# A change to a kernel

A Trainium2 kernel in Tile for eight cores. Each change is traced through the code before it is run; then its result is given, and at the end why.

## The inputs

From the reference program:

~~~python
D_MODEL = 1024
BATCH = 1
SEQ = 512
DEPTH = 1
NSA_HEADS = 8
NSA_KV_HEADS = 2
HEAD_DIM = 64
NSA_WIDTH = NSA_HEADS * HEAD_DIM
KV_WIDTH = NSA_KV_HEADS * HEAD_DIM
POOL_WIDTH = D_MODEL - NSA_WIDTH
POOL_GROUPS = 4
POOL_GROUP_DIM = POOL_WIDTH // POOL_GROUPS
POOL_WINDOWS = (2, 4, 8, 16)
N_GATES = 3 * NSA_HEADS
IN_WIDTH = NSA_WIDTH + 6 * KV_WIDTH + N_GATES + POOL_WIDTH
CMP_BLOCK = 32
CMP_STRIDE = 16
CMP_HIDDEN = 256
SLC_BLOCK = 64
SLC_COUNT = 16
WINDOW = 512
Q_BLOCK = 128
NEG = -1e30
FORCE = 1e6
N_BUCKETS = 32
MAX_DISTANCE = 128
PEER_HEADS = 8
PEER_KEYS = 128
PEER_EXPERTS = PEER_KEYS * PEER_KEYS
PEER_QDIM = 256
PEER_TOPK = 16
TOKEN_CHUNK = 128
ALPHA = (2 * DEPTH) ** 0.25
BETA = (8 * DEPTH) ** -0.25
LN_EPS = 1e-5
kernel_name = "nsa_pool_peer_hybrid_deepnorm"
_drawn_inputs = setup_float32
def setup_float32(seed: int = 0) -> dict:
    key = jax.random.key(0)
    ks = jax.random.split(key, 24)
    nrm = jax.random.normal
    L, D = DEPTH, D_MODEL
    f = CMP_BLOCK * HEAD_DIM
    return {
        "x": nrm(ks[0], (BATCH, SEQ, D), jnp.float32),
        "w_in": nrm(ks[1], (L, D, IN_WIDTH), jnp.float32) * D ** -0.5,
        "rel_table": nrm(ks[2], (N_BUCKETS, NSA_HEADS), jnp.float32) * 0.5,
        "cmp_pe_k": nrm(ks[3], (L, CMP_BLOCK, HEAD_DIM), jnp.float32) * 0.1,
        "cmp_pe_v": nrm(ks[4], (L, CMP_BLOCK, HEAD_DIM), jnp.float32) * 0.1,
        "cmp_k_w1": nrm(ks[5], (L, f, CMP_HIDDEN), jnp.float32) * f ** -0.5,
        "cmp_k_w2": nrm(ks[6], (L, CMP_HIDDEN, HEAD_DIM), jnp.float32) * CMP_HIDDEN ** -0.5,
        "cmp_v_w1": nrm(ks[7], (L, f, CMP_HIDDEN), jnp.float32) * f ** -0.5,
        "cmp_v_w2": nrm(ks[8], (L, CMP_HIDDEN, HEAD_DIM), jnp.float32) * CMP_HIDDEN ** -0.5,
        "pool_w": nrm(ks[9], (L, POOL_GROUPS, POOL_GROUP_DIM, POOL_GROUP_DIM), jnp.float32) * POOL_GROUP_DIM ** -0.5,
        "pool_scale": 1.0 + 0.02 * nrm(ks[10], (L, POOL_WIDTH), jnp.float32),
        "w_out": nrm(ks[11], (L, D, D), jnp.float32) * (D ** -0.5) * BETA,
        "ln1_g": 1.0 + 0.02 * nrm(ks[12], (L, D), jnp.float32),
        "ln1_b": 0.02 * nrm(ks[13], (L, D), jnp.float32),
        "peer_wq": nrm(ks[14], (L, D, PEER_HEADS * PEER_QDIM), jnp.float32) * D ** -0.5,
        "peer_subkeys": nrm(ks[15], (L, 2, PEER_KEYS, PEER_QDIM // 2), jnp.float32) * (PEER_QDIM // 2) ** -0.5,
        "peer_u": nrm(ks[16], (L, PEER_EXPERTS, D), jnp.float32) * D ** -0.5,
        "peer_v": nrm(ks[17], (L, PEER_EXPERTS, D), jnp.float32) * BETA,
        "ln2_g": 1.0 + 0.02 * nrm(ks[18], (L, D), jnp.float32),
        "ln2_b": 0.02 * nrm(ks[19], (L, D), jnp.float32),
    }
def setup_float32(seed=0):
    import zlib
    import numpy as np
    out = dict(_drawn_inputs(seed))
    spreads = {}
    factors = {'cmp_pe_k': 16.272, 'pool_scale': 2.671, 'ln2_g': 8.469, 'ln2_b': 8.28}
    for name, (base, spread) in spreads.items():
        noise = np.random.default_rng([zlib.crc32(name.encode()), seed]).standard_normal(out[name].shape)
        drawn = base * np.exp(spread * noise) if base else spread * noise
        out[name] = __import__('jax').numpy.asarray(drawn.astype(out[name].dtype))
    for name, factor in factors.items():
        out[name] = (out[name] * factor).astype(out[name].dtype)
    return out
def setup_inputs():
    return {k: jnp.asarray(v).astype(jnp.bfloat16) for k, v in setup_float32(0).items()}
~~~

## The kernel

This version passes the check below. Parts that the changes do not touch are left out, as marked.

~~~python
import math
import numpy as np
import ml_dtypes
from concourse import mybir
import concourse.bass as bass
AF = mybir.ActivationFunctionType
ALU = mybir.AluOpType
AX = mybir.AxisListType
BF = mybir.dt.bfloat16
# ... lines 10 to 16 stand in the diff
ALPHA = 2.0 ** 0.25
EPS = 1e-5
WINDOWS = (2, 4, 8, 16)
RECTS = ((0, 1, 16), (1, 1, 8), (2, 2, 5), (4, 4, 3), (8, 8, 1))
NCAND = sum(na * nb for _, na, nb in RECTS)
def input_shard_spec():
    return {
        "rel_table": (None, CORES),
        "cmp_k_w1": (None, None, QUAD),
        "cmp_v_w1": (None, None, QUAD),
        "cmp_k_w2": (None, QUAD, None),
        "cmp_v_w2": (None, QUAD, None),
        "pool_scale": (None, CORES),
        "peer_wq": (None, None, CORES),
        "peer_u": (None, CORES, None),
        "peer_v": (None, CORES, None),
    }
def _bias_onehot():
    m = np.arange(1024)
    d = 511 - m
    dd = np.maximum(d, 0)
    large = 16 + (np.log(np.maximum(dd, 1).astype(np.float32) / np.float32(16)) / np.float32(math.log(8.0)) * np.float32(16)).astype(np.int32)
    bucket = np.where(dd < 16, dd, np.minimum(large, 31))
    oh = np.zeros((33, 1024), np.float32)
    for j in range(1024):
        oh[bucket[j] if d[j] >= 0 else 32, j] = 1.0
    return oh.astype(ml_dtypes.bfloat16)
def _pool_band():
    out = np.zeros((4, 128, 3, 128), np.float32)
    for w, win in enumerate(WINDOWS):
        s = np.arange(128)[:, None]
        t = np.arange(128)[None, :]
        inside = (s <= t) & (s > t - win)
        out[w, :, 0, :] = inside / np.minimum(t + 1, win) - (s == t)
        out[w, :, 1, :] = inside / win - (s == t)
        out[w, :, 2, :] = ((s - 128) > t - win) / win
    return out.astype(np.float16)
def kernel(tc, ins, outs):
    nc = tc.nc
    pe, dve, act, pool, sp = nc.tensor, nc.vector, nc.scalar, nc.gpsimd, nc.sync
    x, w_in = ins["x"][0], ins["w_in"][0]
    eye = np.eye(128, dtype=np.float32)
    sums_ = np.tile(np.eye(32, dtype=np.float32), (4, 4))
    qm = np.kron(np.eye(4, dtype=np.float32), np.ones((32, 1), np.float32))
    kvgrp = np.kron(np.eye(2, dtype=np.float32), np.ones((1, 4), np.float32))
    c16 = nc.inline_tensor(eye.astype(np.float16), name="c16")
    cJ = nc.inline_tensor(eye[::-1].astype(ml_dtypes.bfloat16), name="cJ")
    csums = nc.inline_tensor(sums_, name="csums")
    cqm = nc.inline_tensor(qm, name="cqm")
    ckvg = nc.inline_tensor(kvgrp, name="ckvg")
# ... lines 67 to 74 stand in the diff
        tc.add_manual_dep(inst.ins, dep.ins.name, mybir.DependencyInfo(mybir.DependencyClass.Sync, mybir.DependencyReason.DATA), reason="order")
# ... lines 76 to 114 stand in the diff
        pool.dma_start(out=band[:], in_=cband[bass.ds(gpg, 1), :, :, :].rearrange("o p a c -> p (o a) c"))
        poolw = wp.tile([128, 64], BF, name="poolw")
# ... lines 117 to 219 stand in the diff
                for a in range(8):
# ... lines 221 to 226 stand in the diff
            dve.tensor_reduce(g.rearrange("p i c -> p (i c)"), gm[:], axis=AX.X, op=ALU.add)
# ... lines 228 to 234 stand in the diff
                o = pz[:, 128 * n:128 * n + 128]
                pe.matmul(o, vz[:, i, 128:256], band[:, 0 if i == 0 else 1, :], start=True, stop=i == 0)
                if i:
# ... lines 238 to 246 stand in the diff
        iok = wp.tile([128, 4, 128], I32, name="iok")
        pool.iota(iok[:], [[0, 4], [1, 128]], base=0, channel_multiplier=0)
        ioc = wp.tile([128, 2, NCAND], I32, name="ioc")
        off = 0
        for a0, na, nb in RECTS:
            pool.iota(ioc[:, :, off:off + na * nb], [[0, 2], [16, na], [1, nb]], base=16 * a0, channel_multiplier=0)
            off += na * nb
        io16 = wp.tile([128, 2, 16, 32], F16, name="io16")
# ... lines 255 to 337 stand in the diff
                cc.remote_dma_broadcast_einops(crc[:], cat[th][:].rearrange("p (s f) -> p s f", s=8), remote_sem=cc.sems[0], rearrange="R p S f -> S p R f")
                cc.wait_inc(cc.sems[0], 16, acquire=[crc[:]])
            return crc
        def rstd_of(st, tag):
            se = wp.tile([128, 4, 6], F32, name=f"se{tag}")
            dve.tensor_tensor(se[:], st[:].unsqueeze(1).to_broadcast([128, 4, 6]), qmask[:].unsqueeze(2).to_broadcast([128, 4, 6]), op=ALU.mult)
            pst = bank("C", 2, (128, 24))
            pe.matmul(pst[:], sums[:], se[:].rearrange("p q n -> p (q n)"), start=True, stop=True)
            mv = wp.tile([128, 2], F32, name=f"mv{tag}")
            dve.bn_aggr(mv[:], pst[:])
            vr = wp.tile([128, 2], F32, name=f"vr{tag}")
            pool.tensor_scalar(vr[:, 0:1], mv[:, 1:2], EPS, None, op0=ALU.add)
            pool.tensor_tensor(vr[:, 1:2], vr[:, 0:1], mhalf[:], op=ALU.pow)
            return mv[:, 0:1], vr[:, 1:2]
        hT = [None, None]
        hall = [None, None]
        def mix(th, crc):
            pm = bank("A", 3, (128, 256))
            for r in range(8):
                for q in range(4):
                    pe.matmul(pm[32 * q:32 * q + 32, :], crc[:, r, :], wo[:, r, 256 * q:256 * q + 256], start=r == 0, stop=r == 7, tile_position=(0, 32 * q))
            rr = wp.tile([128, 256], F32, name=f"rr{th}")
            dve.scalar_tensor_tensor(rr[:], xq[:, th, :], ALPHA, pm[:], op0=ALU.mult, op1=ALU.add)
            st1 = wp.tile([128, 6], F32, name=f"st1{th}")
            dve.bn_stats(st1[:], rr[:])
            mu, rstd = rstd_of(st1, f"a{th}")
            dve.scalar_tensor_tensor(rr[:], rr[:], mu, gln[:, 0, :], op0=ALU.subtract, op1=ALU.mult)
            nrm = wp.tile([128, 256], F16, name=f"nrm{th}")
            dve.scalar_tensor_tensor(nrm[:], rr[:], rstd, gln[:, 1, :], op0=ALU.mult, op1=ALU.add)
            ptr = bank("B", 2, (128, 2, 128), F16)
            for c in range(2):
                pe.transpose(ptr[:, c, :], nrm[:, 128 * c:128 * c + 128], id16[:])
            hT[th] = wp.tile([128, 8, 32], F16, name=f"hT{th}")
            dve.tensor_copy(hT[th][:].rearrange("p (q c) t -> p c q t", c=2), ptr[:].rearrange("p c (q t) -> p c q t", t=32))
        def share_h(th):
            hall[th] = wp.tile([128, 8, 256], F16, name=f"hall{th}", tag=("xT", "hall1")[th])
            with tc.collective(replica_groups=GROUPS, shared_outs=[hall[th][:]], sems=1) as cc:
# ... lines 375 to 393 stand in the diff
        A = [wp.tile([128, 16, 256], BF, name=f"A{th}") for th in range(2)]
        lT = [None, None]
        lrc = [None, None]
        def gelu_pair(th, ep):
            ps = bank("A", 3, (128, 2, 256))
            for k in range(2):
                e = 2 * ep + k
                for a in range(8):
                    mm = pe.matmul(ps[:, k, :], uT[e // 8][:, e // 4 % 2, a, 128 * (e % 4):128 * (e % 4) + 128], hall[th][:, a, :, :], start=a == 0, stop=a == 7)
            act.activation(A[th][:, 2 * ep:2 * ep + 2, :], ps[:], AF.Gelu)
            return mm
        def query(th):
            qh = wp.tile([128, 2, 256], F16, name=f"qh{th}")
            ps = bank("A", 3, (128, 2, 256))
            for half in range(2):
                for a in range(8):
                    pe.matmul(ps[:, half, :], wq[:, a, 128 * half:128 * half + 128], hall[th][:, a, :, :], start=a == 0, stop=a == 7)
                dve.tensor_copy(qh[:, half, :].rearrange("p (g s a) -> p s g a", g=2, a=16), ps[:, half, :].rearrange("p (s g a) -> p s g a", g=2, a=16))
            return qh
        def scores(th, qh):
            ps = bank("B", 2, (128, 4, 128))
            for half in range(2):
                for g in range(2):
                    pe.matmul(ps[:, 2 * half + g, :], qh[:, half, 128 * g:128 * g + 128], skT[:, half, :], start=True, stop=True)
            return ps
        def route(th, ps):
            top = wp.tile([128, 2, 2, 16], F32, name=f"top{th}")
            spk = tp.tile([128, 4, 128], F32, name="spk", bufs=1)
            dve.scalar_tensor_tensor(spk[:].bitcast(I32), ps[:].bitcast(I32), -128, iok[:], op0=ALU.bitwise_and, op1=ALU.bitwise_or)
            for half in range(2):
                for g in range(2):
                    dve.max(top[:, half, g, 0:8], spk[:, 2 * half + g, :])
                    tmp = tp.tile([128, 128], F32, name="tmpm", bufs=4)
                    dve.match_replace(tmp[:], top[:, half, g, 0:8], spk[:, 2 * half + g, :], -3e38)
                    dve.max(top[:, half, g, 8:16], tmp[:])
            idi = tp.tile([128, 2, 32], I32, name="idi")
            dve.tensor_scalar(idi[:], top[:].rearrange("p a h k -> p a (h k)").bitcast(I32), 127, None, op0=ALU.bitwise_and)
            idm = tp.tile([128, 2, 16, 32], F16, name="idm", bufs=1)
            for l in range(2):
                pool.tensor_copy(idm[:, l].rearrange("p a (h k) -> p a h k", h=2), idi[:, l, :].rearrange("p (h a) -> p a h", h=2).unsqueeze(3).to_broadcast([128, 16, 2, 16]))
            cand = tp.tile([128, 2, NCAND], F32, name="cand", bufs=1)
            off = 0
            for a0, na, nb in RECTS:
                dve.tensor_tensor(
                    cand[:, :, off:off + na * nb].rearrange("p h (a b) -> p h a b", b=nb),
                    top[:, 0, :, a0:a0 + na].unsqueeze(3).to_broadcast([128, 2, na, nb]),
                    top[:, 1, :, 0:nb].unsqueeze(2).to_broadcast([128, 2, na, nb]), op=ALU.add)
                off += na * nb
            cpk = tp.tile([128, 2, NCAND], F32, name="cpk", bufs=1)
            dve.scalar_tensor_tensor(cpk[:].bitcast(I32), cand[:].bitcast(I32), -256, ioc[:], op0=ALU.bitwise_and, op1=ALU.bitwise_or)
            best = tp.tile([128, 2, 16], F32, name="best")
            for g in range(2):
                dve.max(best[:, g, 0:8], cpk[:, g, :])
                tmp = tp.tile([128, NCAND], F32, name="tmpc", bufs=2)
# ... lines 448 to 450 left out
            ge = tp.tile([128, 2, 16], F32, name="ge")
            dve.tensor_tensor(ge[:], best[:], best[:, :, 0:1].to_broadcast([128, 2, 16]), op=ALU.subtract)
            act.activation(ge[:], ge[:], AF.Tanh, scale=0.5)
            gx = tp.tile([128, 2, 16], F32, name="gx")
            dve.tensor_scalar(gx[:], ge[:], -1.0, 1.0, op0=ALU.mult, op1=ALU.add)
            dve.reciprocal(gx[:], gx[:])
            dve.scalar_tensor_tensor(gx[:], ge[:], 1.0, gx[:], op0=ALU.add, op1=ALU.mult)
            rki = tp.tile([128, 2, 32], I32, name="rki")
# ... lines 459 to 461 left out
            rkf = tp.tile([128, 2, 32], F16, name="rkf")
            dve.tensor_copy(rkf[:], rki[:])
            eq = tp.tile([128, 2, 16, 32], F16, name="eq", bufs=1)
            dve.tensor_tensor(eq[:], io16[:], rkf[:].unsqueeze(2).to_broadcast([128, 2, 16, 32]), op=ALU.is_equal)
            dve.tensor_tensor(eq[:], eq[:], idm[:], op=ALU.mult)
            for n in (8, 4, 2):
                dve.tensor_tensor(eq[:, :, 0:n, :], eq[:, :, 0:n, :], eq[:, :, n:2 * n, :], op=ALU.add)
            dve.tensor_tensor(lst[:, :, 0:2, :].rearrange("p h l k -> p l h k"), eq[:, :, 0, :].rearrange("p l (h k) -> p l h k", h=2), eq[:, :, 1, :].rearrange("p l (h k) -> p l h k", h=2), op=ALU.add)
            gs = tp.tile([128, 2], F32, name="gs")
            dve.tensor_reduce(gs[:], gx[:], axis=AX.X, op=ALU.add)
            dve.reciprocal(gs[:], gs[:])
            dve.tensor_tensor(lst[:, :, 2, :], gx[:], gs[:].unsqueeze(2).to_broadcast([128, 2, 16]), op=ALU.mult)
# ... lines 474 to 478 left out
        def lists(th):
            plt = bank("C", 2, (128, 3, 32), F16)
            for l in range(3):
                pe.transpose(plt[:, l, :], lrc[th][:, l].rearrange("p r k -> p (r k)"), id16[0:32, 0:32])
# ... lines 483 to 485 left out
        def gates_of(th, j):
            ts = slice(TP * j, TP * j + TP)
            def bc(l):
                return lT[th][:, l, ts].unsqueeze(1).to_broadcast([128, 128, TP])
# ... lines 490 to 493 left out
            dve.tensor_tensor(oa, oa, bc(2), op=ALU.mult)
            ws = tp.tile([128, 128, TP], BF, name="ws", bufs=2)
            for g in range(TP // 4):
                pw = bank("BC"[g % 2], 2, (128, 4, 128))
                for t in range(4):
                    pe.matmul(pw[:, t, :], ob[:, :, 4 * g + t], oa[:, :, 4 * g + t], start=True, stop=True)
                act.copy(ws[:, :, 4 * g:4 * g + 4].rearrange("p i t -> p t i"), pw[:])
            wr = wp.tile([128, 8, 16, TP], BF, name=f"wr{th}{j}", tag=f"wr{j}")
# ... lines 502 to 505 left out
        def weigh(th, j, e):
            av = A[th][:, e, :].rearrange("p (r j t) -> p r j t", r=8, t=TP)[:, :, j, :]
            dve.tensor_tensor(av, av, wrs[th, j][:, :, e, :], op=ALU.mult)
        with tc.manual_schedule(engines={PE}):
            sc0 = scores(0, query(0))
            gelu_pair(0, 0)
        share_h(1)
        load_u(2)
        load_u(3)
# ... lines 515 to 517 left out
        with tc.manual_schedule(engines={PE, ACT}):
            for step in STEPS:
                if step == "Q1":
                    route(1, scores(1, query(1)))
                elif step[0] == "L":
                    lists(int(step[1]))
                elif step[0] == "W":
# ... lines 525 to 529 left out
                else:
                    mm = gelu_pair(*step)
                    if n >= 4 and n < 12:
                        c = n - 4
                        after(sp.dma_start(out=v[c // 4][:, 2 * (c % 4):2 * (c % 4) + 2, :], in_=vv[:, 2 * c:2 * c + 2, :]), mm)
# ... lines 535 to 539 left out
        def expert_out(th, q, cs):
            nc_ = len(cs)
            ps = bank("A", 3, (128, 2, 256))
            for k, c in enumerate(cs):
                dt_ = 2 * q + c
                for e in range(16):
                    pe.matmul(ps[:, k, :], v[e // 8][:, e % 8, 128 * dt_:128 * dt_ + 128], A[th][:, e, :], start=e == 0, stop=e == 15)
            so = tp.tile([128, 8, 2, 32], F16, name="so", bufs=2)
            act.copy(so[:, :, 0:nc_, :].rearrange("p s k t -> p k s t"), ps[:, 0:nc_, :].rearrange("p k (s t) -> p k s t", s=8))
# ... lines 549 to 553 left out
        def combine(part, py, last=False):
# ... lines 555 to 558 left out
            if last:
                ya = wp.tile([128, 32], F16, name="ya")
                dve.tensor_scalar(ya[:], ht[:, 0, :], ALPHA, None, op0=ALU.mult)
                o = py[32 * q:32 * q + 32, 128 * cs[0]:128 * cs[0] + 128]
                pe.matmul(o, ya[:], id16[:], start=True, stop=False, tile_position=tpos)
                for r in range(8):
                    pe.matmul(o, ro[:, r, 0, :], id16[:], start=False, stop=r == 7, tile_position=tpos)
                return
            rs = tp.tile([128, nc_, 32], F32, name=f"rs{nc_}")
            dve.tensor_reduce(rs[:], ro[:].rearrange("p r k t -> p k t r"), axis=AX.X, op=ALU.add)
            yc = tp.tile([128, nc_, 32], F16, name=f"yc{nc_}")
            dve.scalar_tensor_tensor(yc[:], ht, ALPHA, rs[:], op0=ALU.mult, op1=ALU.add)
            for k, c in enumerate(cs):
                pe.matmul(py[32 * q:32 * q + 32, 128 * c:128 * c + 128], yc[:, k, :], id16[:], start=True, stop=True, tile_position=tpos)
        def finish(th, py):
# ... lines 574 to 577 left out
            dve.scalar_tensor_tensor(yy[:], py[:], mu, gln[:, 2, :], op0=ALU.subtract, op1=ALU.mult)
            yo = wp.tile([128, 256], BF, name=f"yo{th}")
            dve.scalar_tensor_tensor(yo[:], yy[:], rstd, gln[:, 3, :], op0=ALU.mult, op1=ALU.add)
            every = wp.tile([128, 8, 256], BF, name=f"every{th}", tag=("xT", "oab0")[th])
# ... lines 582 to 584 left out
            for q in range(4):
                eng = sp if q % 2 == 0 else act
                eng.dma_start(out=ov[th, q], in_=every[32 * q:32 * q + 32, :, :])
        parts = [(0, q, (0, 1)) for q in range(4)] + [(1, q, (0, 1)) for q in range(3)] + [(1, 3, (0,)), (1, 3, (1,))]
        py = bank("D", 1, (128, 256))
        done = []
        with tc.manual_schedule(engines={PE}):
            for n, part in enumerate(parts):
# ... lines 593 to 595 left out
                if n == 4:
                    finish(0, py)
                    py = bank("D", 1, (128, 256))
            combine(done[-1], py, last=True)
            finish(1, py)
~~~

## The check

Each version is built for the chip and then run in the instruction-level simulator with its race detector on. The run must end, and the outputs must be finite and agree with the reference within bounds. A version can fail by a data race, a semaphore race, a deadlock, NaN or inf, wrong values, a read of memory that it has not written, or a refusal by the build. The simulator fills memory that was never written with NaN and refuses most reads of bytes that still belong to an earlier tile. Tile gives a tile its slot at its first write; tiles of one tag take their slots in the order in which the code first writes them, while other ready work may be reordered; a deadlock over slots is found when the kernel is built.

## Change 1, to the kernel above

~~~diff
--- before.py
+++ after.py
@@ -10,7 +10,7 @@
 F32 = mybir.dt.float32
 F16 = mybir.dt.float16
 I32 = mybir.dt.int32
-PE, ACT = mybir.EngineType.PE, mybir.EngineType.Activation
+PE, ACT, DVE = mybir.EngineType.PE, mybir.EngineType.Activation, mybir.EngineType.DVE
 GROUPS = [list(range(8))]
 CORES = ("core_a", "core_b", "hbm")
 QUAD = ("core_b", "hbm")
@@ -67,8 +67,8 @@
     coh = nc.inline_tensor(_bias_onehot(), name="coh")
     cband = nc.inline_tensor(_pool_band(), name="cband")
     csel = nc.inline_tensor(np.eye(8, dtype=np.float32), name="csel")
+    aid = act.partition_id()
     pid = sp.partition_id()
-    grp = pid // 4
     gid = pool.partition_id()
     gpg = gid // 2
     def after(inst, dep):
@@ -76,39 +76,44 @@
     with tc.sbuf_pool(name="w", bufs=1) as wp, tc.sbuf_pool(name="t", bufs=2) as tp, tc.psum_pool(name="ps", bufs=1) as pp:
         def bank(tag, bufs, shape=(128, 512), dt=F32):
             return pp.tile(list(shape), dt, name=f"ps_{tag}", tag=tag, bufs=bufs)
+        xT = wp.tile([128, 8, 512], BF, name="xT", tag="xT")
+        sp.dma_start_transpose(out=xT[:], in_=x[:, :])
+        early = wp.tile([128, 8192], BF, name="early", tag="uT1")
+        w = early[:, 0:5312].rearrange("p (a c) -> p a c", a=8)
+        w1 = early[:, 5376:7424].rearrange("p (a c) -> p a c", a=32)
+        wv = w_in.rearrange("(a p) c -> p a c", p=128)
+        def wload(eng, dst, src, n):
+            eng.dma_start(out=w[:, :, dst:dst + n], in_=wv[:, :, src])
+        wload(act, 256, bass.ds(512 + (aid // 4) * 64, 64), 64)
+        wload(act, 320, bass.ds(640 + (aid // 4) * 64, 64), 64)
+        act.dma_start(out=w1[0:64, :, :], in_=ins["cmp_k_w1"][0].rearrange("(a p) h -> p a h", p=64))
+        act.dma_start(out=w1[64:128, :, :], in_=ins["cmp_v_w1"][0].rearrange("(a p) h -> p a h", p=64))
+        wload(act, 0, bass.ds(aid * 64, 64), 64)
         tab = wp.tile([33, 1], BF, name="tab")
         dve.memset(tab[:], -1e30)
         oh = wp.tile([33, 1024], BF, name="oh", tag="oh")
         act.dma_start(out=oh[:], in_=coh[:, :])
         act.dma_start(out=tab[0:32, :], in_=ins["rel_table"][:, :])
-        wz = wp.tile([128, 512], BF, name="wz")
-        dve.memset(wz[:], 0.0)
-        xT = wp.tile([128, 8, 512], BF, name="xT", tag="xT")
-        sp.dma_start_transpose(out=xT[:], in_=x[:, :])
-        early = wp.tile([128, 8192], BF, name="early", tag="uT1")
-        w = early[:, 0:5312].rearrange("p (a c) -> p a c", a=8)
-        wv = w_in.rearrange("(a p) c -> p a c", p=128)
-        def wload(dst, src, n):
-            sp.dma_start(out=w[:, :, dst:dst + n], in_=wv[:, :, src])
-        wload(256, bass.ds(512 + grp * 64, 64), 64)
-        wload(320, bass.ds(640 + grp * 64, 64), 64)
-        w1 = early[:, 5376:7424].rearrange("p (a c) -> p a c", a=32)
-        sp.dma_start(out=w1[0:64, :, :], in_=ins["cmp_k_w1"][0].rearrange("(a p) h -> p a h", p=64))
-        sp.dma_start(out=w1[64:128, :, :], in_=ins["cmp_v_w1"][0].rearrange("(a p) h -> p a h", p=64))
-        wload(0, bass.ds(pid * 64, 64), 64)
-        wload(128, bass.ds(768 + grp * 64, 64), 64)
-        wload(192, bass.ds(1024 + grp * 64, 64), 64)
-        wload(384, bass.ds(896 + grp * 64, 64), 64)
-        wload(448, bass.ds(1152 + grp * 64, 64), 64)
-        wload(512, bass.ds(1304 + (pid // 2) * 128, 128), 128)
-        wload(640, slice(1280, 1304), 24)
+        wload(sp, 128, bass.ds(768 + (pid // 4) * 64, 64), 64)
+        wload(sp, 192, bass.ds(1024 + (pid // 4) * 64, 64), 64)
         pe_n = wp.tile([32, 128], BF, name="pe_n")
         act.dma_start(out=pe_n[:, 0:64], in_=ins["cmp_pe_k"][0])
         act.dma_start(out=pe_n[:, 64:128], in_=ins["cmp_pe_v"][0])
+        wload(sp, 384, bass.ds(896 + (pid // 4) * 64, 64), 64)
+        wload(sp, 448, bass.ds(1152 + (pid // 4) * 64, 64), 64)
+        wload(sp, 512, bass.ds(1304 + (pid // 2) * 128, 128), 128)
+        wload(sp, 640, slice(1280, 1304), 24)
+        w2 = wp.tile([128, 64], BF, name="w2")
+        act.dma_start(out=w2[0:64, :], in_=ins["cmp_k_w2"][0])
+        act.dma_start(out=w2[64:128, :], in_=ins["cmp_v_w2"][0])
+        wz = wp.tile([128, 512], BF, name="wz")
+        dve.memset(wz[:], 0.0)
         id16 = wp.tile([128, 128], F16, name="id16")
         pool.dma_start(out=id16[:], in_=c16[:, :])
         jrev = wp.tile([128, 128], BF, name="jrev")
         pool.dma_start(out=jrev[:], in_=cJ[:, :])
+        kvg = wp.tile([128, 8], F32, name="kvg")
+        pool.dma_start(out=kvg[:], in_=ckvg[bass.ds(gid // 4, 1), :].to_broadcast([128, 8]))
         gsel = wp.tile([128, 8], F32, name="gsel")
         pool.dma_start(out=gsel[:], in_=csel[bass.ds(gid, 1), :].to_broadcast([128, 8]))
         band = wp.tile([128, 3, 128], F16, name="band")
@@ -117,103 +122,54 @@
         pool.dma_start(out=poolw[:], in_=ins["pool_w"][0][bass.ds(gpg, 1), :, bass.ds((gid % 2) * 64, 64)].rearrange("o c d -> c (o d)"))
         psc = wp.tile([128, 1], BF, name="psc")
         pool.dma_start(out=psc[64:128, :], in_=ins["pool_scale"][:, :].rearrange("o d -> d o"))
-        w2 = wp.tile([128, 64], BF, name="w2")
-        act.dma_start(out=w2[0:64, :], in_=ins["cmp_k_w2"][0])
-        act.dma_start(out=w2[64:128, :], in_=ins["cmp_v_w2"][0])
-        kvg = wp.tile([128, 8], F32, name="kvg")
-        pool.dma_start(out=kvg[:], in_=ckvg[bass.ds(gid // 4, 1), :].to_broadcast([128, 8]))
-        wo = wp.tile([128, 8, 1024], BF, name="wo", tag="wo")
-        for hf in range(2):
-            sp.dma_start(out=wo[64 * hf:64 * hf + 64, :, :], in_=ins["w_out"][0][512 * hf:512 * hf + 512, :].rearrange("(r p) d -> p r d", p=64))
         sums = wp.tile([128, 128], F32, name="sums")
         pool.dma_start(out=sums[:], in_=csums[:, :])
         qmask = wp.tile([128, 4], F32, name="qmask")
         pool.dma_start(out=qmask[:], in_=cqm[:, :])
-        xq = wp.tile([128, 2, 256], BF, name="xq")
-        gln = wp.tile([128, 4, 256], BF, name="gln")
-        for q in range(4):
-            sl = slice(32 * q, 32 * q + 32)
-            for th in range(2):
-                sp.dma_start(out=xq[sl, th, :], in_=x[bass.ds(256 * th + pid * 32, 32), 256 * q:256 * q + 256])
-        for n, k in enumerate(("ln1_g", "ln1_b", "ln2_g", "ln2_b")):
-            row = ins[k][:, :]
-            act.dma_start(out=gln[:, n, :], in_=bass.AP(row.tensor, row.offset, [[256, 4], [0, 32], [1, 256]]))
-        wq = wp.tile([128, 8, 256], BF, name="wq")
-        sp.dma_start(out=wq[:], in_=ins["peer_wq"][0].rearrange("(a p) c -> p a c", p=128))
-        skT = wp.tile([128, 2, 128], BF, name="skT")
-        uT = [wp.tile([128, 2, 8, 512], BF, name="uT0"), None]
-        def load_u(a):
-            if a == 2:
-                uT[1] = wp.tile([128, 2, 8, 512], BF, name="uT1", tag="uT1")
-            return sp.dma_start_transpose(out=uT[a // 2][:, a % 2], in_=ins["peer_u"][0][a * 512:(a + 1) * 512, :])
-        grow = wp.tile([1, 1024], BF, name="grow", tag="rr")
-        for j in range(2):
-            pg = bank("A", 3)
-            pe.matmul(pg[0:1, :], tab[:], oh[:, 512 * j:512 * j + 512], start=True, stop=True)
-            dve.tensor_copy(grow[:, 512 * j:512 * j + 512], pg[0:1, :])
-        hank = wp.tile([128, 896], BF, name="hank")
-        g0 = grow[0:1, 0:896]
-        act.dma_start(out=hank[:], in_=bass.AP(g0.tensor, g0.offset, [list(g0.ap[0]), [1, 128], [1, 896]]))
-        def warm(n, src, out=None):
+        def warm(n, src):
             pw_ = bank("D", 1)
             for _ in range(n):
                 pe.matmul(pw_[:], src[:, 0:128], src[:, 0:512], start=True, stop=True)
-        warm(14, wz)
+        grow = wp.tile([1, 1024], BF, name="grow")
+        hank = wp.tile([128, 896], BF, name="hank")
         kcv = wp.tile([128, 544], F16, name="kcv")
         qT = wp.tile([128, 512], F16, name="qT")
         kT = wp.tile([128, 512], F16, name="kT")
-        ppe = bank("B", 2, (128, 32), BF)
+        vz = wp.tile([128, 4, 256], F16, name="vz")
+        gate = wp.tile([128, 4, 3], F32, name="gate")
+        cat = [wp.tile([128, 256], F16, name=f"cat{th}") for th in range(2)]
+        psf = wp.tile([128, 1], F32, name="psf")
         idb = wp.tile([32, 32], BF, name="idb")
-        dve.tensor_copy(idb[:], id16[0:32, 0:32])
-        def compress():
+        hid = wp.tile([128, 31], F16, name="hid")
+        hb = wp.tile([128, 1], F32, name="hb")
+        cmine = wp.tile([128, 32], F16, name="cmine")
+        call = wp.tile([128, 8, 32], F16, name="call")
+        lsum = wp.tile([128, 4, 3], F32, name="lsum")
+        kcT = wp.tile([128, 31], F16, name="kcT")
+        vcm = wp.tile([31, 64], F16, name="vcm")
+        pcT = wp.tile([31, 4, 128], F16, name="pcT")
+        dve.memset(cmine[:], 0.0)
+        def project(ps, col, steps):
+            for a in steps:
+                pe.matmul(ps[:], w[:, a, col:col + 128], xT[:, a, :], start=a == 0, stop=a == 7)
+        def compress_hidden():
             ph = bank("C", 2, (128, 33))
             for pos in range(32):
                 for kv in range(2):
                     sl = slice(64 * kv, 64 * kv + 64)
                     pe.matmul(ph[sl, :], w1[sl, pos, :], kcv[sl, pos:pos + 513:16], start=pos == 0, stop=pos == 31)
-            hid = wp.tile([128, 31], F16, name="hid")
-            hb = wp.tile([128, 1], F32, name="hb")
             dve.tensor_copy(hb[:], ph[:, 32:33])
             act.activation(hid[:], ph[:, 0:31], AF.Gelu, bias=hb[:])
+        def compress_out():
             pk = bank("C", 2, (128, 31))
             for kv in range(2):
                 sl = slice(64 * kv, 64 * kv + 64)
                 pe.matmul(pk[sl, :], w2[sl, :], hid[sl, :], start=True, stop=True)
-            cmine = wp.tile([128, 32], F16, name="cmine")
-            dve.memset(cmine[:], 0.0)
             dve.tensor_copy(cmine[:, 0:31], pk[:])
-            call = wp.tile([128, 8, 32], F16, name="call")
             with tc.collective(replica_groups=GROUPS, shared_outs=[call[:]], sems=1) as cc:
                 cc.remote_dma_broadcast_einops(call[:], cmine[:], remote_sem=cc.sems[0], repeat="R p f -> S p R f")
                 cc.wait_inc(cc.sems[0], 16, acquire=[call[:]])
-            for hf in range(2):
-                sp.dma_start_transpose(out=skT[:, hf, :], in_=ins["peer_subkeys"][0][hf])
-            load_u(0)
-            return call
-        for col, dst in ((256, "c"), (0, "q"), (128, "k")):
-            ps = bank("A", 3)
-            for a in range(8):
-                if dst == "q":
-                    for hf in range(2):
-                        pe.matmul(ps[64 * hf:64 * hf + 64, :], w[:, a, 0:64], xT[:, a, :], start=a == 0, stop=a == 7)
-                else:
-                    pe.matmul(ps[:], w[:, a, col:col + 128], xT[:, a, :], start=a == 0, stop=a == 7)
-            if dst == "c":
-                pe.transpose(ppe[:], pe_n[:], idb[:])
-                dve.tensor_copy(kcv[:, 512:544], ppe[:])
-                dve.tensor_copy(kcv[:, 0:512], ps[:])
-                call = compress()
-            elif dst == "q":
-                act.mul(qT[:], ps[:], 0.125)
-            else:
-                dve.tensor_copy(kT[:], ps[:])
-        vz = wp.tile([128, 4, 256], F16, name="vz")
-        gate = wp.tile([128, 4, 3], F32, name="gate")
-        cat = [wp.tile([128, 256], F16, name=f"cat{th}") for th in range(2)]
-        psf = wp.tile([128, 1], F32, name="psf")
-        dve.tensor_copy(psf[64:128, :], psc[64:128, :])
-        def values(th):
-            gts = tp.tile([128, 2, 24], F32, name="gts")
+        def values(th, gts):
             for n in range(2):
                 i = 2 * th + n
                 ps = bank("A", 3)
@@ -221,6 +177,7 @@
                     pe.matmul(ps[:, 0:280], xT[:, a, 128 * i:128 * i + 128], w[:, a, 384:664], start=a == 0, stop=a == 7)
                 dve.tensor_copy(vz[:, i, :], ps[:, 0:256])
                 act.copy(gts[:, n, :], ps[:, 256:280])
+        def gates(th, gts):
             gm = tp.tile([128, 6, 8], F32, name="gm")
             dve.tensor_tensor(gm[:], gts[:].rearrange("p i (c h) -> p (i c) h", h=8), gsel[:].unsqueeze(1).to_broadcast([128, 6, 8]), op=ALU.mult)
             g = gate[:, 2 * th:2 * th + 2, :]
@@ -228,7 +185,7 @@
             act.activation(g, g, AF.Exp, scale=-1.0)
             dve.tensor_scalar(g, g, 1.0, None, op0=ALU.add)
             dve.reciprocal(g, g)
-        def pool_mix(th):
+        def pool_window(th):
             pz = bank("B", 2, (128, 256))
             for n in range(2):
                 i = 2 * th + n
@@ -238,9 +195,179 @@
                     pe.matmul(o, vz[:, i - 1, 128:256], band[:, 2, :], start=False, stop=True)
             yT = tp.tile([128, 256], F16, name="yT")
             dve.tensor_copy(yT[:], pz[:])
+            return yT
+        def pool_out(th, yT):
             pq = bank("B", 2, (128, 256))
             pe.matmul(pq[64:128, :], poolw[:], yT[:], start=True, stop=True)
             act.activation(cat[th][64:128, :], pq[64:128, :], AF.Copy, scale=psf[64:128, :])
+        def compressed_kv():
+            cw = wp.tile([128, 8, 32], F16, name="cw")
+            dve.tensor_tensor(cw[:], call[:], kvg[:].unsqueeze(2).to_broadcast([128, 8, 32]), op=ALU.mult)
+            cs_ = wp.tile([128, 31], F32, name="cs_")
+            dve.tensor_reduce(cs_[:], cw[:, :, 0:31].rearrange("p r n -> p n r"), axis=AX.X, op=ALU.add)
+            dve.tensor_copy(kcT[:], cs_[:])
+        def compressed_scores():
+            pc = bank("A", 3, (128, 4, 31))
+            for i in range(4):
+                pe.matmul(pc[:, i, :], qT[0:64, 128 * i:128 * i + 128], kcT[0:64, :], start=True, stop=False)
+                j0 = 415 - 128 * i
+                pe.matmul(pc[:, i, :], jrev[:], hank[:, j0:j0 + 481:16], start=False, stop=True)
+            mc = wp.tile([128, 4], F32, name="mc")
+            dve.tensor_reduce(mc[:], pc[:], axis=AX.X, op=ALU.max)
+            dve.tensor_scalar(mc[:], mc[:], -1e20, None, op0=ALU.max)
+            sc = wp.tile([128, 4, 31], F32, name="sc")
+            dve.tensor_tensor(sc[:], pc[:], mc[:].unsqueeze(2).to_broadcast([128, 4, 31]), op=ALU.subtract)
+            pcm = wp.tile([128, 4, 31], F16, name="pcm")
+            act.activation(pcm[:], sc[:], AF.Exp)
+            pvt = bank("B", 2, (31, 128), F16)
+            pe.transpose(pvt[:], kcT[:], id16[:])
+            dve.tensor_copy(vcm[:], pvt[:, 64:128])
+            dve.tensor_reduce(lsum[:, :, 0], pcm[:], axis=AX.X, op=ALU.add)
+            dve.tensor_scalar(lsum[:, :, 0], lsum[:, :, 0], 1e-30, None, op0=ALU.max)
+            return pcm
+        def compressed_probs(pcm):
+            pct = bank("B", 2, (31, 4, 128), F16)
+            for i in range(4):
+                pe.transpose(pct[:, i, :], pcm[:, i, :], id16[:])
+            dve.tensor_copy(pcT[:], pct[:])
+        UNITS = ((1, 0), (1, 1), (0, 0), (0, 1), (3, 0), (3, 1), (2, 0), (2, 1))
+        probs, probsT, heads, joined = {}, {}, {}, {}
+        def score(k):
+            i, a = UNITS[k]
+            n = 128 * (i + 1)
+            sl = slice(64 * a, 64 * a + 64)
+            ps = bank("A", 3)
+            pe.matmul(ps[:, 0:n], qT[sl, 128 * i:128 * i + 128], kT[sl, 0:n], start=True, stop=False)
+            pe.matmul(ps[:, 0:n], jrev[:], hank[:, 384 - 128 * i:512], start=False, stop=True)
+            nm = tp.tile([128, 1], F32, name="nm", bufs=4)
+            dve.tensor_reduce(nm[:], ps[:, 0:n], axis=AX.X, op=ALU.max, negate=True)
+            probs[k] = tp.tile([128, 512], F16, name="p", bufs=3)
+            act.activation(probs[k][:, 0:n], ps[:, 0:n], AF.Exp, bias=nm[:], accum_out=lsum[:, i, 1 + a:2 + a])
+        def turn(k):
+            i, a = UNITS[k]
+            pt = bank("B", 2, (128, 4, 128), F16)
+            for kb in range(i + 1):
+                pe.transpose(pt[:, kb, :], probs[k][:, 128 * kb:128 * kb + 128], id16[:])
+            probsT[k] = tp.tile([128, 4, 128], F16, name="pT", bufs=3)
+            if k % 2:
+                dve.tensor_copy(probsT[k][:, 0:i + 1, :], pt[:, 0:i + 1, :])
+            else:
+                act.copy(probsT[k][:, 0:i + 1, :], pt[:, 0:i + 1, :])
+        def weigh_values(k):
+            i, a = UNITS[k]
+            if a == 0:
+                heads[i] = bank("C", 2, (128, 3, 64))
+            for kb in range(i + 1):
+                pe.matmul(heads[i][:, 1 + a, :], probsT[k][:, kb, :], vz[:, kb, 64 * a:64 * a + 64], start=kb == 0, stop=kb == i)
+        def join(i):
+            po = heads[i]
+            pe.matmul(po[:, 0, :], pcT[:, i, :], vcm[:], start=True, stop=True)
+            cf = tp.tile([128, 3], F32, name="cf")
+            dve.reciprocal(cf[:], lsum[:, i, :])
+            dve.tensor_tensor(cf[:], cf[:], gate[:, i, :], op=ALU.mult)
+            o1 = tp.tile([128, 64], F32, name="o1")
+            dve.tensor_scalar(o1[:], po[:, 0, :], cf[:, 0:1], None, op0=ALU.mult)
+            o2 = tp.tile([128, 64], F32, name="o2")
+            dve.scalar_tensor_tensor(o2[:], po[:, 1, :], cf[:, 1:2], o1[:], op0=ALU.mult, op1=ALU.add)
+            joined[i] = tp.tile([128, 64], F16, name="o3")
+            dve.scalar_tensor_tensor(joined[i][:], po[:, 2, :], cf[:, 2:3], o2[:], op0=ALU.mult, op1=ALU.add)
+        def nsa_out(th):
+            pn = bank("D", 1, (64, 256), F16)
+            for n in range(2):
+                pe.transpose(pn[:, 128 * n:128 * n + 128], joined[2 * th + n][:], id16[:])
+            dve.tensor_copy(cat[th][0:64, :], pn[:])
+        wo = wp.tile([128, 8, 1024], BF, name="wo", tag="wo")
+        xq = wp.tile([128, 2, 256], BF, name="xq")
+        gln = wp.tile([128, 4, 256], BF, name="gln")
+        wq = wp.tile([128, 8, 256], BF, name="wq")
+        skT = wp.tile([128, 2, 128], BF, name="skT")
+        uT = [wp.tile([128, 2, 8, 512], BF, name="uT0"), None]
+        def load_u(a):
+            if a == 2:
+                uT[1] = wp.tile([128, 2, 8, 512], BF, name="uT1", tag="uT1")
+            return sp.dma_start_transpose(out=uT[a // 2][:, a % 2], in_=ins["peer_u"][0][a * 512:(a + 1) * 512, :])
+        def late_loads(dep):
+            wov = ins["w_out"][0].rearrange("(h r p) d -> p h r d", h=2, p=64)
+            for c in range(2):
+                for hf in range(2):
+                    after(sp.dma_start(out=wo[64 * hf:64 * hf + 64, 4 * c:4 * c + 4, :], in_=wov[:, hf, 4 * c:4 * c + 4, :]), dep)
+            for th in range(2):
+                after(sp.dma_start(out=xq[:, th, :], in_=x[bass.ds(256 * th + pid * 32, 32), :].rearrange("t (q c) -> q t c", q=4)), dep)
+            for n, k in enumerate(("ln1_g", "ln1_b", "ln2_g", "ln2_b")):
+                row = ins[k][:, :]
+                after(sp.dma_start(out=gln[:, n, :], in_=bass.AP(row.tensor, row.offset, [[256, 4], [0, 32], [1, 256]])), dep)
+            for hf in range(2):
+                after(sp.dma_start_transpose(out=skT[:, hf, :], in_=ins["peer_subkeys"][0][hf]), dep)
+        gts = [wp.tile([128, 2, 24], F32, name=f"gts{th}") for th in range(2)]
+        with tc.manual_schedule(engines={PE, ACT, DVE}):
+            for j in range(2):
+                pg = bank("A", 3)
+                pe.matmul(pg[0:1, :], tab[:], oh[:, 512 * j:512 * j + 512], start=True, stop=True)
+                dve.tensor_copy(grow[:, 512 * j:512 * j + 512], pg[0:1, :])
+            g0 = grow[0:1, 0:896]
+            act.dma_start(out=hank[:], in_=bass.AP(g0.tensor, g0.offset, [list(g0.ap[0]), [1, 128], [1, 896]]))
+            dve.tensor_copy(idb[:], id16[0:32, 0:32])
+            warm(4, wz)
+            ps = bank("A", 3)
+            project(ps, 256, range(8))
+            ppe = bank("B", 2, (128, 32), BF)
+            pe.transpose(ppe[:], pe_n[:], idb[:])
+            dve.tensor_copy(kcv[:, 0:512], ps[:])
+            dve.tensor_copy(kcv[:, 512:544], ppe[:])
+            ps = bank("A", 3)
+            for a in range(8):
+                for hf in range(2):
+                    pe.matmul(ps[64 * hf:64 * hf + 64, :], w[:, a, 0:64], xT[:, a, :], start=a == 0, stop=a == 7)
+            qdone = act.mul(qT[:], ps[:], 0.125)
+            compress_hidden()
+            psk = bank("A", 3)
+            project(psk, 128, range(3))
+            compress_out()
+            late_loads(qdone)
+            project(psk, 128, range(3, 8))
+            dve.tensor_copy(kT[:], psk[:])
+            dve.tensor_copy(psf[64:128, :], psc[64:128, :])
+            values(0, gts[0])
+            score(0)
+            score(1)
+            gates(0, gts[0])
+            yT = pool_window(0)
+            turn(0)
+            score(2)
+            turn(1)
+            pool_out(0, yT)
+            weigh_values(0)
+            score(3)
+            compressed_kv()
+            weigh_values(1)
+            turn(2)
+            values(1, gts[1])
+            pcm = compressed_scores()
+            turn(3)
+            weigh_values(2)
+            compressed_probs(pcm)
+            weigh_values(3)
+            join(1)
+            join(0)
+            score(4)
+            nsa_out(0)
+            score(5)
+            gates(1, gts[1])
+            yT = pool_window(1)
+            turn(4)
+            score(6)
+            pool_out(1, yT)
+            turn(5)
+            weigh_values(4)
+            score(7)
+            turn(6)
+            weigh_values(5)
+            join(3)
+            turn(7)
+            weigh_values(6)
+            weigh_values(7)
+            join(2)
+            nsa_out(1)
         TP = 16
         iot = wp.tile([128, 128, TP], F16, name="iot")
         pool.iota(iot[:], [[1, 128], [0, TP]], base=0, channel_multiplier=0, allow_small_or_imprecise_dtypes=True)
@@ -255,83 +382,6 @@
         pool.iota(io16[:], [[0, 2], [1, 16], [0, 32]], base=0, channel_multiplier=0, allow_small_or_imprecise_dtypes=True)
         mhalf = wp.tile([128, 1], F32, name="mhalf")
         pool.memset(mhalf[:], -0.5)
-        lsum = wp.tile([128, 4, 3], F32, name="lsum")
-        kcT = wp.tile([128, 31], F16, name="kcT")
-        vcm = wp.tile([31, 64], F16, name="vcm")
-        def compressed_kv():
-            cw = wp.tile([128, 8, 32], F16, name="cw")
-            dve.tensor_tensor(cw[:], call[:], kvg[:].unsqueeze(2).to_broadcast([128, 8, 32]), op=ALU.mult)
-            cs_ = wp.tile([128, 31], F32, name="cs_")
-            dve.tensor_reduce(cs_[:], cw[:, :, 0:31].rearrange("p r n -> p n r"), axis=AX.X, op=ALU.add)
-            dve.tensor_copy(kcT[:], cs_[:])
-            pvt = bank("C", 2, (31, 128), F16)
-            pe.transpose(pvt[:], kcT[:], id16[:])
-            dve.tensor_copy(vcm[:], pvt[:, 64:128])
-        def attend(th):
-            tiles = (2 * th + 1, 2 * th)
-            pos_ = {}
-            pcs = [bank("C", 2, (128, 2, 31)), None]
-            pn = bank("D", 1, (64, 256), F16)
-            its = slice(2 * th, 2 * th + 2)
-            pcT = wp.tile([31, 2, 128], F16, name=f"pcT{th}")
-            def cmp_scores():
-                pc = pcs[0]
-                for n, i in enumerate((2 * th, 2 * th + 1)):
-                    pe.matmul(pc[:, n, :], qT[0:64, 128 * i:128 * i + 128], kcT[0:64, :], start=True, stop=False)
-                    j0 = 415 - 128 * i
-                    pe.matmul(pc[:, n, :], jrev[:], hank[:, j0:j0 + 481:16], start=False, stop=True)
-                mc = tp.tile([128, 2], F32, name="mc")
-                dve.tensor_reduce(mc[:], pc[:], axis=AX.X, op=ALU.max)
-                dve.tensor_scalar(mc[:], mc[:], -1e20, None, op0=ALU.max)
-                sc = tp.tile([128, 2, 31], F32, name="sc")
-                dve.tensor_tensor(sc[:], pc[:], mc[:].unsqueeze(2).to_broadcast([128, 2, 31]), op=ALU.subtract)
-                pcm = tp.tile([128, 2, 31], F16, name="pcm")
-                act.activation(pcm[:], sc[:], AF.Exp)
-                dve.tensor_reduce(lsum[:, its, 0], pcm[:], axis=AX.X, op=ALU.add)
-                dve.tensor_scalar(lsum[:, its, 0], lsum[:, its, 0], 1e-30, None, op0=ALU.max)
-                pct = bank("B", 2, (31, 2, 128), F16)
-                for n in range(2):
-                    pe.transpose(pct[:, n, :], pcm[:, n, :], id16[:])
-                dve.tensor_copy(pcT[:], pct[:])
-            for i in tiles:
-                n = 128 * (i + 1)
-                po = bank("C", 2, (128, 3, 64))
-                for a in range(2):
-                    sl = slice(64 * a, 64 * a + 64)
-                    ps = bank("A", 3)
-                    pe.matmul(ps[:, 0:n], qT[sl, 128 * i:128 * i + 128], kT[sl, 0:n], start=True, stop=False)
-                    pe.matmul(ps[:, 0:n], jrev[:], hank[:, 384 - 128 * i:512], start=False, stop=True)
-                    nm = tp.tile([128, 1], F32, name="nm", bufs=4)
-                    dve.tensor_reduce(nm[:], ps[:, 0:n], axis=AX.X, op=ALU.max, negate=True)
-                    p = tp.tile([128, 512], F16, name="p", bufs=3)
-                    act.activation(p[:, 0:n], ps[:, 0:n], AF.Exp, bias=nm[:], accum_out=lsum[:, i, 1 + a:2 + a])
-                    pt = bank("B", 2, (128, 4, 128), F16)
-                    for kb in range(i + 1):
-                        pe.transpose(pt[:, kb, :], p[:, 128 * kb:128 * kb + 128], id16[:])
-                    pT = tp.tile([128, 4, 128], F16, name="pT", bufs=3)
-                    if a:
-                        dve.tensor_copy(pT[:, 0:i + 1, :], pt[:, 0:i + 1, :])
-                    else:
-                        act.copy(pT[:, 0:i + 1, :], pt[:, 0:i + 1, :])
-                    for kb in range(i + 1):
-                        pe.matmul(po[:, 1 + a, :], pT[:, kb, :], vz[:, kb, 64 * a:64 * a + 64], start=kb == 0, stop=kb == i)
-                if i == tiles[0]:
-                    if th == 0:
-                        compressed_kv()
-                    cmp_scores()
-                pe.matmul(po[:, 0, :], pcT[:, i - 2 * th, :], vcm[:], start=True, stop=True)
-                cf = tp.tile([128, 3], F32, name="cf")
-                dve.reciprocal(cf[:], lsum[:, i, :])
-                dve.tensor_tensor(cf[:], cf[:], gate[:, i, :], op=ALU.mult)
-                o1 = tp.tile([128, 64], F32, name="o1")
-                dve.tensor_scalar(o1[:], po[:, 0, :], cf[:, 0:1], None, op0=ALU.mult)
-                o2 = tp.tile([128, 64], F32, name="o2")
-                dve.scalar_tensor_tensor(o2[:], po[:, 1, :], cf[:, 1:2], o1[:], op0=ALU.mult, op1=ALU.add)
-                o3 = tp.tile([128, 64], F16, name="o3")
-                dve.scalar_tensor_tensor(o3[:], po[:, 2, :], cf[:, 2:3], o2[:], op0=ALU.mult, op1=ALU.add)
-                k = 128 * (i - 2 * th)
-                pe.transpose(pn[:, k:k + 128], o3[:], id16[:])
-            dve.tensor_copy(cat[th][0:64, :], pn[:])
         def to_tokens(th):
             crc = wp.tile([128, 8, 32], F16, name=f"crc{th}")
             with tc.collective(replica_groups=GROUPS, shared_outs=[crc[:]], sems=1) as cc:
@@ -375,19 +425,15 @@
                 cc.remote_dma_broadcast_einops(hall[th][:], hT[th][:].rearrange("p a t -> p (a t)"), remote_sem=cc.sems[0], repeat="R p f -> S p R f")
                 cc.wait_inc(cc.sems[0], 16, acquire=[hall[th][:]])
             hall[th] = hall[th][:].rearrange("p r (a t) -> p a r t", t=32)
-        values(0)
-        pool_mix(0)
-        attend(0)
         crc0 = to_tokens(0)
+        load_u(0)
+        with tc.high_priority(offset=2000):
+            mix(0, crc0)
+        crc1 = to_tokens(1)
+        share_h(0)
         load_u(1)
-        values(1)
-        pool_mix(1)
-        attend(1)
-        with tc.high_priority(offset=1000):
-            mix(0, crc0)
-        share_h(0)
-        crc1 = to_tokens(1)
-        with tc.high_priority(offset=1000):
+        after(sp.dma_start(out=wq[:], in_=ins["peer_wq"][0].rearrange("(a p) c -> p a c", p=128)), qdone)
+        with tc.high_priority(offset=2000):
             mix(1, crc1)
         v = [wp.tile([128, 8, 1024], BF, name=f"v{c}", tag=("v0", "wo")[c]) for c in range(2)]
         vv = ins["peer_v"][0].rearrange("(a p) d -> p a d", p=128)
~~~

### Trace

1. Hunks in order.
- (a) `DVE` is named beside `PE, ACT`.
- (b) `aid = act.partition_id()` is added and `grp` goes.
- (c) Loads are reordered: `xT` first, two `w` slices, `w1` and the q slice on the ACT queue, the rest of the `w` slices on SP. `kvg`, `w2` and `wz` move. `wo`, `xq`, `gln`, `wq`, `skT` and `uT` loads move later. `grow` loses tag "rr". `warm` loses a parameter.
- (d) Projection, compression, gates, pooling and attention become small functions. `pvt` moves from tag C to B, the compressed scores become one A tile for four row blocks, and `pcT` becomes one [31,4,128] tile.
- (e) One block `manual_schedule(engines={PE, ACT, DVE})` calls them.
- (f) The tail becomes crc0, `load_u(0)`, mix 0, crc1, share 0, `load_u(1)`, `wq`, mix 1.

2. Loads and indices. `aid` is read on ACT and used only in `act.dma_start`; `pid` is used only in SP loads. The q slice is `aid * 64`; kv slices are 512, 640, 768, 1024, 896 and 1152 plus 64 times core//4; destinations 256, 320, 0, 128, 192, 384, 448, 512 and 640 together cover 0 to 664. That is the full 664 columns (8·664 = 5312), so nothing in `w` stays unwritten. `w1` is filled in both halves. No printed line still uses `grp`.

3. Late loads. `wov` is "(h r p) d" with h=2, r=8, p=64, so row 512h+64r+p lands in partition 64h+p, slot r, which matches the old load. c = 0 and 1 cover r 0..7. `xq` takes 32 rows as [4,32,256] into [128,256]: partition 32q+t, columns 256q on, as the four old DMAs did. `gln` has the same four-by-32 source pattern. `skT` is written for hf 0 and 1. `wq` is written before `query`. All of them hang on `qdone`, an `act.mul` whose inputs are `w` and `xT`, neither waiting for a late load. No cycle starts here.

4. Do the transposes form a second stream? `xT`, `skT` and every `load_u` are issued on SP; ACT issues plain copies only. The Trainium skill's DMA page warns about transposes on different streams; here there is one. Against remote sends, Tile serializes transposes in code order: call, skT, crc0, u0, crc1, hall0, u1. Each waits only on an earlier item.

5. PSUM tag A, three slots, run by hand. Order: pg0, pg1, c, q, psk, v0, v1, s0, s1, s2, s3, v2, v3, pc, s4..s7.
- First trips: q needs pg0 free, by the first `grow` copy. psk needs pg1 free, by the second. v0 needs c free, by the `kcv` copy.
- Middle: s0 needs psk, released by the `kT` copy, which DVE meets before `values(0)`. s1 needs v0's DVE copy and ACT gate copy, both earlier. v2 needs s1's max and Exp; pc needs s3.
- Last: s6 needs pc, whose readers are the DVE max and subtract before `turn(3)`; s7 needs s4's Exp.
Every release stands earlier in its engine's order.

6. Tag B, two slots. Order: ppe, pz, pt0, pt1, pq, pt2, pvt, pt3, pct, pz, pt4, pq, pt5, pt6, pt7.
- pt1 needs pz, freed by `yT`. pq needs pt0, freed by the ACT copy before exp 2.
- pt2 needs pt1's DVE copy, issued before `compressed_kv`.
- pvt needs pq's ACT read; pt3 needs pt2's ACT copy; pct needs the `vcm` copy, which precedes the `pcm` reduction on DVE.
- In the second half pt4 needs the `pcT` copy, and pq needs the second `yT`.
No tile waits for a later one.

7. Tags C and D. C: ph, pk, heads 1, heads 0, heads 3, heads 2. heads 1 follows the `hb` copy and Gelu; heads 0 follows the `cmine` copy. heads 3 opens at `weigh_values(4)`, after `join(1)`; heads 2 at `weigh_values(6)`, after `join(0)`. D: warm, pn0, pn1; pn1 needs the copy of pn0 into `cat[0]`. After the block, `pst` in mix takes C when a joined head is read out.

8. SBUF rings. `p` has three: p3 needs p0, read by `turn(0)` before `score(3)`; p7 needs p4, read by `turn(4)` before `score(7)`. `pT` has three: pT3 needs `weigh_values(0)`, pT7 needs `weigh_values(4)`, which stands before `turn(7)`. `nm` has four: nm4 needs exp 0. `o3` has two: `joined[3]` needs `joined[1]`, read in `nsa_out(0)`; `joined[2]` needs `joined[0]`, read there too. `yT` and `gm` have two uses each.

9. Can the engine orders cross? ACT issues the `hank` DMA, which waits for DVE's `grow` copies; those wait for PE over `oh` and `tab`, loaded before the block. ACT's gate Exp waits for the DVE reduce after nm0 and nm1, which need PE only. DVE `compressed_kv` waits for `call`; every core's send needs `cmine`, copied earlier on DVE and PE without any later work. PE meanwhile runs on; `compressed_scores` then needs `kcT`. ACT's `pcm` Exp follows `sc`; the DVE reduction follows that Exp. The graph has no back edge.

10. Accumulation bits. `psk` is opened with three steps, interrupted by `pk` in a C bank, then continued with `start=a == 0` false. By the PSUM page a start clears only its own bank, so A is untouched. In heads i the three column groups are opened and closed one after another; `join` uses start and stop together. A cleared bit keeps data, so columns 1 and 2 remain readable. `pc` closes each of four groups in turn.

11. Values and first writers. `compressed_scores` uses j0 = 415, 287, 159, 31; the last index is 415+480 = 895, inside `hank`'s 896. `pcT[:, i, :]` is indexed by the same i as `pct`. `lsum[:, i, 0]` comes from the four-block reduction, columns 1 and 2 from `accum_out`, all before `join(i)`. `gate` rows 0,1 come from `gates(0)` before `join(1)`; rows 2,3 from `gates(1)` before `join(3)`. Units 0..3 use vz 0 and 1 after `values(0)`; units 4..7 after `values(1)`. `cmine` column 31 is zeroed by the memset. `psf` precedes `pool_out`; `cat` rows 64..127 by ACT and 0..63 by DVE are both written.

12. Tail. `hall0` takes tag "xT" after the last `xT` reads in `values(1)`, and the collective's receiver owns that release through `shared_outs`. crc1 now precedes share 0 on all cores alike; neither crc1 nor mix 0 needs hall 0. Mix 0 at high priority depends on crc0, and its A, B and C tiles come after the block's tiles of those tags. Tag "uT1" passes from `early` to `load_u(2)` after all projections.

13. Space and operands. `grow` may add 2 KiB at most; the other moved tiles nearly balance. Pool engine work touches no PSUM. PSUM stays at 3+2+2+1 banks. Whether a hidden line passed `out=` to `warm` cannot be seen.

14. Weighing. No printed line leads to a fault. The riskiest new access is the in-order DVE read of `call` within the three-engine manual block; it is closed by `dve.tensor_copy(cmine[:, 0:31], pk[:])` standing earlier in every core's order. A slot deadlock would be the leading alternative, and the hand run found none. The forecast is a pass.

Verdict before the run: it passes the check (chance of passing: 83 in 100).

### Result

The version passed the check.

## Why change 1 passed

A near version deadlocked:

~~~text
concourse.bass_interp.DeadlockException: Deadlock detected!
Tile ps_C_465 (needed by I-466, InstMatmult from kernel.py::231) is waiting for a slot of tag 'C' of pool 'ps' (bufs=2); all of that tag's slots are held by ps_C_395, ps_C_463.
If the tiles on a line above must be live at the same time, raise bufs= for their tag or give some of them another tag.
Core 0, ins I-467, InstMatmult from kernel.py::231 deadlocked waiting for instruction I-466, InstMatmult from kernel.py::231 to start in instruction I-467
Core 0, ins I-468, InstMatmult from kernel.py::231 deadlocked waiting for instruction I-467, InstMatmult from kernel.py::231 to start in instruction I-468
[cut]
~~~

From that version to this one:

~~~diff
--- before.py
+++ after.py
@@ -208,5 +208,5 @@
             dve.tensor_copy(kcT[:], cs_[:])
         def compressed_scores():
-            pc = bank("C", 2, (128, 4, 31))
+            pc = bank("A", 3, (128, 4, 31))
             for i in range(4):
                 pe.matmul(pc[:, i, :], qT[0:64, 128 * i:128 * i + 128], kcT[0:64, :], start=True, stop=False)
@@ -220,5 +220,5 @@
             pcm = wp.tile([128, 4, 31], F16, name="pcm")
             act.activation(pcm[:], sc[:], AF.Exp)
-            pvt = bank("C", 2, (31, 128), F16)
+            pvt = bank("B", 2, (31, 128), F16)
             pe.transpose(pvt[:], kcT[:], id16[:])
             dve.tensor_copy(vcm[:], pvt[:, 64:128])
@@ -227,5 +227,5 @@
             return pcm
         def compressed_probs(pcm):
-            pct = bank("C", 2, (31, 4, 128), F16)
+            pct = bank("B", 2, (31, 4, 128), F16)
             for i in range(4):
                 pe.transpose(pct[:, i, :], pcm[:, i, :], id16[:])
~~~

The tightest place is tag "C" inside the three-engine manual block. `weigh_values(0)` opens `heads[1]` and `weigh_values(2)` opens `heads[0]`, each through `heads[i] = bank("C", 2, (128, 3, 64))`. Two slots are then full. Their last accesses are in `join(1)` and `join(0)`, and both stand after `compressed_probs(pcm)`. Each join also multiplies with `pcT[:, i, :]`, which comes from `pct`.

The near version allocated `pct = bank("C", 2, (31, 4, 128), F16)`. That tile waits for a head to be released, a head is released only after its join, and the join needs `pcT` copied from that same tile. The message agrees: ps_C_465, first written at `kernel.py::231`, waits while ps_C_395 and ps_C_463 hold both slots. Counted from the hunk header, that line is `pe.transpose(pct[:, i, :], pcm[:, i, :], id16[:])`. The holders are likely heads 1 and heads 0; the message gives only their numbers.

Here `pct = bank("B", 2, (31, 4, 128), F16)` breaks the cycle. Its slot comes free with `dve.tensor_copy(vcm[:], pvt[:, 64:128])`, earlier in DVE order, and it leaves with the copy into `pcT`. The deciding rule, that a tile waits until a slot of its tag is released, is in the message.

On a chip. No chip run of this version is shown, and a pass in the simulator leaves that open.

The trace in hindsight. The forecast was right. Steps 6 and 7 decided it: 6 puts pct in B behind the `vcm` copy, and 7 leaves C to ph, pk and the heads, each released before its slot is needed again.

Step 2 is false in "cover 0 to 664" and "nothing in `w` stays unwritten": the q load fills columns 0 to 63 and the next destination is 128, so 64 to 127 stay unwritten and 600 of 664 are loaded. It is harmless, since q reads `w[:, a, 0:64]` and the other reads start at 128, 256 and 384.

Step 12's release "through `shared_outs`" is a guess, and step 13's space sum rests partly on unprinted lines; the pass shows only that neither point failed in the check, not by which mechanism the slot was released.

To carry over. When a PSUM tile is moved to another tag in a manually ordered block, list the tiles of that tag still open at its first write, and check that they do not hold all of that tag's slots with each of them released only after work that needs the new tile's result.
